# A change to a kernel

A Trainium2 kernel in raw Bass. Each change is traced through the code before it is run; then its result is given, and at the end why.

## The inputs

From the reference program:

~~~python
D_MODEL = 1024
BATCH = 1
SEQ = 256
DEPTH = 2
GRID_W = 64
CTX_LEN = 256
D_FF = ((8 * D_MODEL // 3 + 255) // 256) * 256
HALF_STEP = 0.5
N_MOD = 9
RMS_EPS = 1e-6
NEG_INF = -1e30
CONV_CH = D_MODEL // 4
CONV_K = 3
POOL_CH = D_MODEL // 4
POOL_WINDOWS = (2, 4, 8, 16)
POOL_GROUP = POOL_CH // 4
NA_HEAD_DIM = 64
NA_CH = D_MODEL // 2
NA_HEADS = NA_CH // NA_HEAD_DIM
NA_KH_MAX = 8
NA_KW = 16
NA_QC = 16
NA_KB = NA_QC + NA_KW - 1
D_MIX = CONV_CH + POOL_CH + NA_CH
OFF_B = CONV_CH
OFF_C = 2 * CONV_CH
OFF_P = 3 * CONV_CH
OFF_Q = 3 * CONV_CH + POOL_CH
OFF_K = OFF_Q + NA_CH
OFF_V = OFF_K + NA_CH
D_IN = OFF_V + NA_CH
HEAD_DIM = 64
SWA_Q_HEADS = 8
SWA_KV_HEADS = 2
SWA_WINDOW = 128
SB_HEADS = 8
SB_Q_BLOCK = 128
MOBA_HEADS = 8
MOBA_BLOCK = 256
MOBA_TOPK = 3
MOBA_Q_CHUNK = 16
BRANCH_WIDTH = 512
N_BRANCHES = 3
D_FF_2 = 2816
CONV_WIDTH = 3
ROPE_THETA = 10000.0
D_IN_2 = sum(IN_SIZES)
_drawn_inputs = setup_inputs
def setup_inputs(seed=0):
    out = dict(first_inputs(seed))
    for name, value in second_inputs(seed + 1).items():
        if name != "x":
            out[name + "_2"] = value
    return out
def setup_inputs(seed=0):
    import zlib
    import numpy as np
    out = dict(_drawn_inputs(seed))
    spreads = {}
    factors = {'b_mod': 2.696,
     'norm_g': 3.592,
     'rpb': 8.0,
     'norm_mix_2': 3.762,
     'sinks_2': 7.261,
     'norm_ffn_2': 2.798,
     'conv_b_2': 5.707,
     'norm_final_2': 2.822}
    for name, (base, spread) in spreads.items():
        noise = np.random.default_rng([zlib.crc32(name.encode()), seed]).standard_normal(out[name].shape)
        drawn = base * np.exp(spread * noise) if base else spread * noise
        out[name] = __import__('jax').numpy.asarray(drawn.astype(out[name].dtype))
    for name, factor in factors.items():
        out[name] = (out[name] * factor).astype(out[name].dtype)
    return out
~~~

## The kernel

This version passes the check below. Parts that the changes do not touch are left out, as marked.

~~~python
import concourse.bass as bass
from concourse import mybir
from contextlib import ExitStack
import numpy as np
F32 = mybir.dt.float32
F32R = mybir.dt.float32r
ALU = mybir.AluOpType
ACT = mybir.ActivationFunctionType
AX = mybir.AxisListType
P = 128
D = 1024
KD = D // P
S = 256
DEPTH = 2
DFF = 2816
FT = DFF // P
# ... lines 17 to 19 left out
HD = 64
SCALE = HD ** -0.5
N_IN = 20
N_QKV = 30
N_GATE = 24
SWA_TILES = 6
# ... lines 26 to 29 left out
SLOTS = 4
AHEAD = 3
ROLL = 15 * 31
QUAD = 512
START_QUADS = 4
FINAL_TURNS = {3: (0,), 4: (1, 2), 5: (3,), 6: (4,), 7: (5,)}
FIRST_QUADS = (2, 3, 0, 1)
LAYER_QUADS = 9 * D // QUAD
def constant_table():
# ... lines 39 to 57 stand in the diff
    past = np.where(row[:, None] < row[None, :], 0.0, NEG)
    parts["m_past"] = np.concatenate([past, np.zeros((P, P)), past], 1)
    qcol, kcol = row % 64, np.arange(64)
    start = np.clip(qcol - 8, 0, 48)[:, None]
    ok = (kcol[None, :] >= start) & (kcol[None, :] < start + 16)
    parts["m_near"] = np.where(ok, 3.0e38, NEG)
    t = np.arange(S)
    cnt = np.zeros((P, 2, S))
    for g, w in enumerate((2, 4, 8, 16)):
        lo, hi = np.clip(t - w // 2, 0, S), np.clip(t + w - w // 2, 0, S)
        cnt[HD * (g % 2):HD * (g % 2) + HD, g // 2, :] = 1.0 / (hi - lo).astype(np.float32)
    parts["inv_count"] = cnt.reshape(P, 2 * S)
    at, cols = 0, {}
    for name, a in parts.items():
        cols[name] = (at, at + a.shape[1])
        at += a.shape[1]
    return np.concatenate([a.astype(np.float32) for a in parts.values()], 1), cols
CONSTS, CONST_COLS = constant_table()
FIRST_COLS = CONST_COLS["ident"][1]
# ... lines 77 to 83 left out
def build_program(nc, x, c, ctx, c_ctx, w_mod, b_mod, norm_g, ffn_w_in, ffn_w_out, w_in, conv_w, pool_w,
                  pool_scale, rpb, w_out, final_g, norm_mix_2, w_in_2, b_gate_2, sinks_2, w_branch_2,
                  w_out_2, norm_ffn_2, w_up_2, conv_w_2, conv_b_2, w_down_2, norm_final_2, consts, out):
    K = 1024
    base = 17 * K
    region = {}
    at = base
    for name, size in (("x", 16 * K), ("h", 32 * K), ("g", 40 * K), ("raw", 16 * K), ("hi", 16 * K), ("lo", 16 * K),
                       ("mod", 16 * K), ("bias", 12 * K), ("vt", 9 * K + 256), ("scr", 16 * K)):
        region[name] = at
        at += size
    top = [at]
    def fixed(name, shape, dt, offset):
        return nc.alloc_sbuf_tensor_at(name, shape, dt, offset=offset)
# ... lines 98 to 106 left out
    U = fixed("U", [P, N_IN, 512], F32, region["g"])
# ... lines 108 to 116 left out
    mod_rows = fixed("mod_rows", [P, QUAD], F32, region["mod"] + 4 * K)
    quad_acc = fixed("quad_acc", [P, 2, QUAD], F32, region["mod"] + 4 * K)
    quad_ring = [fixed("quad_ring0", [P, 4, QUAD], F32, region["vt"]), fixed("quad_ring1", [P, 4, QUAD], F32, region["mod"] + 8 * K)]
    quad_first = [fixed("quad_first0", [P, KD, QUAD], F32, region["h"]), fixed("quad_first1", [P, KD, QUAD], F32, region["h"] + 16 * K),
                  fixed("quad_first2", [P, KD, QUAD], F32, region["g"] + 24 * K)]
    X2 = fixed("X2", [P, KD, S], F32, region["x"] + 24 * K)
    gates = fixed("gates", [P, N_GATE, S], F32, region["x"])
    H2_hi = fixed("H2_hi", [P, KD, S], F32R, region["x"] + 32 * K)
    H2_lo = fixed("H2_lo", [P, KD, S], F32R, region["x"] + 40 * K)
    U2 = fixed("U2", [P, N_QKV, S], F32, region["g"])
    merged = fixed("merged", [P, KD, S], F32, region["g"] + 30 * K)
    T2 = fixed("T2", [P, KD, S], F32, region["g"] + 30 * K)
    T_half = [fixed("T_half0", [P, KD, S], F32, region["g"] + 32 * K), fixed("T_half1", [P, KD, S], F32, region["g"] + 8 * K)]
    XG_hi = fixed("XG_hi", [P, KD, S], F32R, region["mod"])
    XG_lo = fixed("XG_lo", [P, KD, S], F32R, region["mod"] + 8 * K)
    spread_copy = fixed("spread_copy", [P, S], F32, region["bias"] + 10 * K)
    G2_hi = fixed("G2_hi", [P, 8, S], F32R, region["g"])
    G2_lo = fixed("G2_lo", [P, 8, S], F32R, region["g"] + 8 * K)
    O_hi = fixed("O_hi", [P, 12, S], F32R, region["mod"])
    O_lo = fixed("O_lo", [P, 12, S], F32R, region["mod"] + 12 * K)
    tokens_out = fixed("tokens_out", [P, 2, D], F32, region["g"] + 16 * K)
# ... lines 138 to 142 left out
    probs_t = fixed("probs_t", [P, 2, 2, 512], F32, region["scr"] + 8 * K)
    sil = fixed("sil", [P, 2, 512], F32, region["scr"])
    g32 = fixed("g32", [P, 2, 512], F32, region["scr"] + 4 * K)
    sq = fixed("sq", [P, 2, 512], F32, region["scr"] + 8 * K)
    sq_sum = fixed("sq_sum", [P, 512], F32, region["scr"] + 12 * K)
    rstd_diag = fixed("rstd_diag", [P, 4, P], F32, region["scr"] + 14 * K)
    sb_z = fixed("sb_z", [P, 4, 2, 384], F32, region["scr"])
# ... lines 150 to 156 stand in the diff
    eps2 = small("eps2", [P, 1])
    gain2 = small("gain2", [P, KD])
    rstd_tok = small("rstd_tok", [P, 4])
    warm = small("warm", [P, 5 + 8 * DEPTH])
    modv = small("modv", [P, 6, 3, KD, 2])
# ... lines 162 to 198 left out
            r += n
    first_pieces = sum(1 for piece in row_pieces if piece[1] == 0)
    def vec(name, index, n=1):
        i = vec_at[name] + index
        return vecs[:, bass.ds(i, n)] if not isinstance(i, int) else vecs[:, i:i + n]
# ... lines 204 to 210 stand in the diff
    STATS = [bank[4], bank[6]]
    MISC, OUT = bank[2], bank[3]
    score2, turn2 = psum[:, 4:6, :], psum[:, 6:8, :]
    BIAS_BANKS = (3, 6, 7)
    def sem(name):
        return nc.alloc_semaphore(name)
    raw_in = [sem(f"raw_in{slot}") for slot in range(SLOTS)]
# ... lines 218 to 228 left out
    acc_free = sem("acc_free")
# ... lines 230 to 273 left out
    misc_read = sem("misc_read")
# ... lines 275 to 286 left out
    o_step = sem("o_step")
    o_done = sem("o_done")
    sb_scores = sem("sb_scores")
    sb_remain = sem("sb_remain")
    sb_scaled = sem("sb_scaled")
    sb_soft = sem("sb_soft")
    sb_diff = sem("sb_diff")
    sb_log = sem("sb_log")
    sb_weight = sem("sb_weight")
# ... lines 296 to 302 stand in the diff
    k_swap_done = sem("k_swap_done")
    merge_step = sem("merge_step")
    final_mul = sem("final_mul")
    final_gain = sem("final_gain")
    final_t = sem("final_t")
# ... lines 308 to 317 left out
        ph = Phase(kind, n, k, width, source, units[0], **more)
        ph.g0 = hidden[0]
        ph.gm0 = hidden[0] - GLU_TILES
        ph.h0 = splits[0] - KD
# ... lines 322 to 327 left out
        before = [p for what, p in plan if what == "gemm"][-1:]
        ph.pend = before[0].quad0 + before[0].n // 4 - 1 if before and before[0].quads else None
# ... lines 330 to 406 left out
        for third, tiles in enumerate(THIRDS):
# ... lines 408 to 414 left out
    for layer in range(DEPTH):
# ... lines 416 to 435 left out
        tiles = (16, 17, 18, 19, 6, 7, 0, 1, 4, 5, 2, 3)
        fill = gemm("fill", 12, KD, width, tile_source(w_in[layer], tiles), moving="h", dst="U", tiles=tiles,
                    widths=(512,) * 4 + (width,) * 8)
        mixed = dict(layer=layer, streams=1 if last else 2, fill=fill)
        plan.append(("mixers", mixed))
        attend = dict(block=1, layer=layer, streams=1 if last else 2, fill=fill, mixed=mixed)
# ... lines 442 to 448 left out
    for layer in range(DEPTH):
        norm("double" if layer == 0 else "plain", gain=("norm_mix", layer * KD))
        gemm("store", SWA_TILES, KD, S, plain_source(w_in_2[layer]), moving="h", dst="U2", f0=0)
        fill = gemm("fill", N_QKV - SWA_TILES + N_GATE, KD, S, plain_source(w_in_2[layer], SWA_TILES * P), moving="h", dst="U2",
                    tiles=tuple(range(SWA_TILES, N_QKV + N_GATE)), widths=(S,) * (N_QKV - SWA_TILES + N_GATE), layer=layer)
        plan.append(("attend", dict(block=2, layer=layer, streams=1, fill=fill)))
# ... lines 455 to 459 left out
             norm_next=n_norm[0])
        norm("plain", gain=("norm_ffn", layer * KD))
        ffn(S, w_up_2[layer], w_down_2[layer], None, True, conv_layer=layer)
    norm("final", gain=("norm_final", 0))
    total = units[0]
    assert quads[0] == DEPTH * LAYER_QUADS
    counts = dict(job=0, masked=0, swa=0, inv=0, pv=0, out=0, vt=0, misc=0, sb=0, rope=0, bias=0)
    all_jobs = []
    def value_step(j, region):
        counts["pv"] += 1
        j["pv"], j["region"], j["out_free"] = counts["pv"], region, counts["out"]
    def out_step(j):
        counts["out"] += 1
        j["out"] = counts["out"]
    def new_job(what, pair, qt, layer):
        swa = what == "swa"
        counts["masked"] += what != "ctx"
        counts["swa"] += swa
        counts["inv"] += 2 if swa else 1
        n = counts["job"]
        counts["job"] += 1
        return dict(n=n, what=what, pair=pair, qt=qt, layer=layer, c0=4 * (n % 4), masked=counts["masked"],
                    swa=counts["swa"], inv=counts["inv"], first=False)
    def add_job(at, j, start, weights, turn, values):
        at(start, "scores", j)
        at(start + weights, "weights", j)
        at(start + turn, "turn", j)
        at(start + values, "values", j)
        if j["what"] != "near" or j["qt"] == 1:
            at(start + values, "out", j)
    IN_TICK = ("values", "sb_values", "weights", "turn", "scores", "sb_scores", "sb_log", "sb_remain", "out", "sb_out",
               "rope_add", "swap", "rope", "turn_v", "bias", "conv_in", "conv_out", "sigmoid", "unit")
    def ordered(ticks):
        return [item for tick in sorted(ticks) for item in sorted(ticks[tick], key=lambda item: IN_TICK.index(item[0]))]
    def block1_items(at_):
        two, layer = at_["streams"] == 2, at_["layer"]
        ticks = {}
        def at(tick, what, arg):
            ticks.setdefault(tick, []).append((what, arg))
        tick = 0
        last_of = {}
        for q in range(at_["fill"].n):
            parts = at_["fill"].more["widths"][q] // S
            for part in range(parts):
                at(tick, "unit", (q, part, parts))
                tick += 1
            last_of[at_["fill"].more["tiles"][q]] = tick - 1
        end = tick
        for j in range(6):
            at(j // 3, "bias", j)
        for j in range(4):
            at(3 + 2 * j, "turn_v", j)
# ... lines 512 to 516 left out
        for m, j in enumerate(jobs):
            if two:
                add_job(at, j, 2 * m, 1, 3, 4)
            else:
                late = m < 7
                add_job(at, j, 2 + 12 * m // 7, 1, 2 + late, 3 + late)
        items = ordered(ticks)
        last_turn = max(i for i, item in enumerate(items) if item[0] == "turn")
        last_value = max(i for i, item in enumerate(items) if item[0] == "values")
        tail = items[last_turn + 1:last_value]
        steps = [("mix_step", k) for k in Y_ORDER]
        items = items[:last_turn] + [("conv_in", None), ("conv_out", None)] + steps[0:1] + [items[last_turn]] + steps[1:2] + \
            [("pooled", None)] + tail + items[last_value:] + steps[2:]
        at_["jobs"] = jobs
        return items
    def block2_items(at_):
        layer = at_["layer"]
        ticks = {}
        def at(tick, what, arg):
# ... lines 536 to 547 stand in the diff
        for m, j in enumerate(jobs):
            add_job(at, j, 3 + 2 * m, 1, 3, 4)
        sb = []
        for pair in range(4):
            z = dict(pair=pair, n=counts["sb"], first=pair == 0)
            counts["sb"] += 1
            sb.append(z)
            at(13 + pair, "sb_scores", z)
            at(17, "sb_log", z)
            at(19 + pair, "sb_remain", z)
            at(21 + pair, "sb_values", z)
            at(21 + pair, "sb_out", z)
        moba = [new_job("moba", pair, 0, layer) for pair in range(4)]
        for m, j in enumerate(moba):
            j["first"] = m == 0
            add_job(at, j, 25 + 4 * m, 2, 3, 4)
        for i, tick in enumerate((42, 44, 48)):
            at(tick, "sigmoid", i)
        at_["jobs"], at_["sb"] = jobs + moba, sb
        return ordered(ticks)
    for kind, ph in plan:
        if kind != "attend":
            continue
        ph["bias0"] = counts["bias"]
        if ph["block"] == 1:
            counts["bias"] += 6
            ph["items"] = block1_items(ph)
        else:
            ph["items"] = block2_items(ph)
        done, seen = [], []
        ph["vt_at"], ph["misc_at"], ph["rope_at"] = {}, {}, {}
        ph["pv0"] = counts["pv"]
        for what, arg in ph["items"]:
# ... lines 581 to 591 left out
                out_step(arg)
            elif what == "scores":
                seen.append(arg["n"])
            elif what == "turn_v":
                ph["vt_at"][arg], ph["misc_at"]["v", arg] = counts["vt"], counts["misc"]
# ... lines 597 to 606 stand in the diff
            all_jobs.append(j)
            j["free_t"] = all_jobs[j["n"] - 2]["pv"] if j["n"] > 1 else 0
        if ph["block"] == 2:
            for z in ph["sb"]:
                z["log0"] = 3 * ph["sb"][0]["n"]
# ... lines 612 to 619 left out
    for kind, ph in plan:
        if kind == "gemm" and ph.kind == "branch":
            ph.more["outs"] = outs
        elif kind == "mixers":
# ... lines 624 to 631 left out
            ph["unit_of"] = {f: ph["fill"].start + q + 1 for q, f in enumerate(ph["fill"].more["tiles"])}
# ... lines 633 to 640 left out
    def stored(at_, tile):
        ph = at_["fill"]
        tiles = ph.more["tiles"]
        return ph.start + (tiles.index(tile) + 1 if tile in tiles else 0)
# ... lines 645 to 647 left out
        what, hp = j["what"], j["pair"]
# ... lines 649 to 691 left out
    def at_least(eng, semaphore, value):
        if isinstance(value, int) and value <= 0:
            return
        eng.wait_ge(semaphore, value)
# ... lines 696 to 699 left out
        if ph.kind in ("glu",) or (m == "h" and ph.more.get("dst") == "U"):
# ... lines 701 to 711 left out
    def _(sp):
# ... lines 713 to 724 left out
        def load(ph, i, u):
            t = ph.start + u + ph.stride * i
            slot = (ph.start + u) % SLOTS
# ... lines 728 to 730 left out
            sp.dma_start(raw[:, slot, 0:kk * cc].rearrange("p (k c) -> p k c", c=cc), weights).then_inc(raw_in[slot], 16)
# ... lines 732 to 738 left out
        for kind, ph in plan:
# ... lines 740 to 767 left out
    def _(act):
        def split_ahead(ph, u, i):
            t = ph.start + u + AHEAD + ph.stride * i
            slot = (ph.start + u + AHEAD) % SLOTS
            if isinstance(t, int) and t >= total:
                return
            act.wait_ge(raw_in[slot], 16 * ((ph.start + u + AHEAD) // SLOTS + 1) + 16 // SLOTS * ph.stride * i)
            at_least(act, acc_done, t - 3)
            act.activation(w_hi[:, slot, :], raw[:, slot, :], ACT.Copy).then_inc(hi_done, 1)
# ... lines 777 to 817 left out
        def high_half(nm, s, k):
            seg = nm["seg"]
            act.wait_ge(n_mul, nm["a0"] + KD * s + k + 1)
            act.activation(H_hi[:, k, s * S:s * S + S], nm["tile"][:, k, :], ACT.Identity,
                           bias=modv[:, seg, 0, k, s:s + 1]).then_inc(h_hi_done, 1)
# ... lines 823 to 846 left out
        def act_gemm(ph):
# ... lines 848 to 865 left out
            def step(i, first, last, n_units=ph.stride):
                for u in range(n_units):
# ... lines 868 to 887 left out
                    elif k == "conv_glu":
# ... lines 889 to 907 left out
                        act.activation(dst[:, u % 2, 0:S], bank[b][:, 0:S], ACT.Identity,
                                       scale=vec("conv_w_2", (layer * 3 + 2) * 2 * FT + f),
                                       bias=vec("conv_b_2", layer * 2 * FT + f)).then_inc(conv0_done, 1)
# ... lines 911 to 940 left out
        def act_norm_stats(nm):
# ... lines 942 to 945 left out
            if nm["kind"] == "first":
                act.wait_ge(tok_sq, 3)
                act.wait_ge(stat_done, 1)
                act.activation(rstd_tok[:, 0:4], row_sum[:, 0:4], ACT.Sqrt, scale=1.0 / D, bias=eps[:, 0:1]).then_inc(rms_done, 1)
# ... lines 950 to 959 left out
        def act_norm(nm):
# ... lines 961 to 976 left out
            if nm["kind"] == "first":
# ... lines 978 to 980 left out
                for k in range(KD):
                    act.wait_ge(n_mul, nm["a0"] + k + 1)
                    for s in range(2):
                        ins = act.activation(H_hi[:, k, s * S:s * S + S], T1[:, k, s * S:s * S + S], ACT.Identity,
                                             bias=modv[:, 0, 0, k, s:s + 1])
# ... lines 986 to 1013 left out
        def act_unit(at_, q, part, parts):
# ... lines 1015 to 1017 left out
            if part == parts - 1:
                f = ph.more["tiles"][q]
# ... lines 1020 to 1024 left out
                elif f < N_QKV:
                    act.activation(U2[:, f, :], src, ACT.Copy).then_inc(acc_free, 1)
                else:
                    act.activation(gates[:, f - N_QKV, :], src, ACT.Identity,
                                   bias=vec("b_gate", at_["layer"] * N_GATE + f - N_QKV)).then_inc(acc_free, 1)
# ... lines 1030 to 1062 left out
        def act_sb_log(z):
            j = z["pair"]
            act.wait_ge(sb_log, z["log0"] + 8 + j)
            act.activation(sb_e[j][:, :, :], sb_e[j][:, :, :], ACT.Ln, bias=ones[:, 0:1]).then_inc(sb_log, 1)
# ... lines 1067 to 1070 left out
        def act_sigmoid(at_, i):
            ph = at_["fill"]
            act.wait_ge(acc_free, ph.start + N_QKV - SWA_TILES + 8 * i + 8)
# ... lines 1074 to 1094 left out
        for kind, ph in plan:
# ... lines 1096 to 1106 left out
    def _(dve):
        def split_ahead(ph, u, i):
            t = ph.start + u + AHEAD + ph.stride * i
            slot = (ph.start + u + AHEAD) % SLOTS
# ... lines 1111 to 1128 left out
        def dve_gains():
            dve.wait_ge(init_copy, n_row_tiles)
            dve.tensor_tensor(gain2[:, :], vec("final_g", 0, KD), vec("norm_mix", 0, KD), ALU.mult).then_inc(gain_done, 1)
# ... lines 1132 to 1135 left out
        def quad_sums(q, to=None):
# ... lines 1137 to 1140 left out
            dve.tensor_reduce(dst, src, AX.X, ALU.add).then_inc(quad_summed, 1)
# ... lines 1142 to 1162 left out
        def quad_fold(q):
# ... lines 1164 to 1168 left out
            dve.tensor_tensor(quad_cols[0:64, 2, :], quad_cols[0:64, 0, :], quad_cols[0:64, 1, :], ALU.add).then_inc(quad_folded, 1)
# ... lines 1170 to 1250 left out
        def spread_raw(ph, u):
# ... lines 1252 to 1254 left out
            dve.tensor_tensor(o, o, spread_copy[:, :], ALU.mult).then_inc(rs_done, 1)
# ... lines 1256 to 1263 left out
        def evict_half(ph, nm, s, u):
# ... lines 1265 to 1270 left out
            dve.scalar_tensor_tensor(X[:, f, cols], o[:, cols], modv[:, ph.more["seg"], 2, f, s:s + 1], X[:, f, cols],
                                     ALU.mult, ALU.add).then_inc(half_free if s == 0 else acc_free, 1)
# ... lines 1273 to 1280 left out
        def scale_half(nm, s, k):
# ... lines 1282 to 1287 left out
            dve.scalar_tensor_tensor(nm["tile"][:, k, :], X[:, k, s * S:s * S + S], modv[:, seg, 1, k, s:s + 1], STATS[s][:, 0:S],
                                     ALU.mult, ALU.mult).then_inc(n_mul, 1)
        def low_half(nm, s, k):
            cols = slice(s * S, s * S + S)
            dve.wait_ge(h_hi_done, nm["h0"] + KD * s + k + 1)
            dve.scalar_tensor_tensor(H_lo[:, k, cols], nm["tile"][:, k, :], modv[:, nm["seg"], 0, k, s:s + 1],
                                     H_hi[:, k, cols].bitcast(F32), ALU.add, ALU.subtract).then_inc(h_lo_done, 1)
# ... lines 1295 to 1324 left out
        def scaled_raw(ph, u):
            t = ph.start + u
            dve.wait_ge(acc_done, t + 1)
            dve.tensor_tensor(U2[:, ph.more["f0"] + u, :], bank[t % 4][:, 0:S], spread_copy[:, :], ALU.mult).then_inc(acc_free, 1)
        def dve_gemm(ph):
# ... lines 1330 to 1339 left out
            def step(i, first, last, n_units=ph.stride):
# ... lines 1341 to 1343 left out
                for u in range(n_units):
# ... lines 1345 to 1356 left out
                    if k == "glu":
                        if v >= 2:
# ... lines 1359 to 1362 left out
                            dve.tensor_tensor(g32[:, v - 2, 0:width], bank[b][:, 0:width], sil[:, v - 2, 0:width],
                                              ALU.mult).then_inc(acc_free, 2)
                    elif k == "conv_glu":
# ... lines 1366 to 1372 left out
                        dve.scalar_tensor_tensor(dst[:, 1:S], bank[b][:, 0:S - 1],
                                                 vec("conv_w_2", (layer * 3 + 1) * 2 * FT + f), dst[:, 1:S],
                                                 ALU.mult, ALU.add).then_inc(conv1_done, 1)
                        dve.wait_ge(conv1_done, m + 1)
                        dve.scalar_tensor_tensor(dst[:, 2:S], bank[b][:, 0:S - 2],
                                                 vec("conv_w_2", layer * 3 * 2 * FT + f), dst[:, 2:S],
                                                 ALU.mult, ALU.add).then_inc(acc_free, 1)
# ... lines 1380 to 1384 left out
                    elif k == "residual":
                        f = 4 * i + u
                        dve.wait_ge(acc_done, t + 1)
                        if ph.more["seg"] is None:
                            dve.tensor_tensor(X2[:, f, :], bank[b][:, 0:S], X2[:, f, :], ALU.add).then_inc(acc_free, 1)
# ... lines 1390 to 1409 left out
                    elif k == "branch":
# ... lines 1411 to 1415 left out
                        if i == 0:
                            dve.tensor_tensor(m, bank[b][:, :], g, ALU.mult).then_inc(acc_free, 1)
                        else:
                            dve.tensor_tensor(tmp, bank[b][:, :], g, ALU.mult).then_inc(acc_free, 1)
                            dve.wait_ge(acc_free, t + 1)
                            dve.tensor_tensor(m, m, tmp, ALU.add).then_inc(merge_step, 1)
# ... lines 1422 to 1437 left out
        def dve_norm_stats(nm):
# ... lines 1439 to 1445 left out
            if nm["kind"] == "double":
                dve.wait_ge(stat_done, nm["set0"] + 1)
                dve.tensor_scalar(rstd_tok[:, 2:4], STAT[:, 0:2], EPS, None, ALU.mult).then_inc(rstd_done, 1)
                dve.wait_ge(rstd_done, nm["root0"] + 1)
                dve.tensor_tensor(rstd_tok[:, 2:4], rstd_tok[:, 2:4], STAT[:, 2:4], ALU.add).then_inc(stat_mixed, 1)
# ... lines 1451 to 1458 left out
        def dve_norm(nm):
# ... lines 1460 to 1474 left out
            if kind == "final":
                dve.wait_ge(rstd_done, nm["root0"] + 1)
                for fh in range(2):
                    dve.wait_ge(final_t, 2)
                    dve.tensor_scalar(tokens_out[:, 0, fh * 512:fh * 512 + 512], bank[4 + fh][:, :], rstd_tok[:, 0:1], None,
                                      ALU.mult).then_inc(final_copy, 1)
                return
            dve.wait_ge(rstd_spread, nm["set0"] + 1)
            if kind == "mod":
                dve.wait_ge(mod_ready, 2 * nm["seg"] + 1)
                seg = nm["seg"]
                for k in range(KD + 2):
                    if k < KD:
                        dve.scalar_tensor_tensor(T1[:, k, 0:S], X[:, k, 0:S], modv[:, seg, 1, k, 0:1], STAT[:, 0:S],
                                                 ALU.mult, ALU.mult).then_inc(n_mul, 1)
                    if k >= 2:
                        dve.wait_ge(h_hi_done, nm["h0"] + k - 1)
                        dve.scalar_tensor_tensor(H_lo[:, k - 2, 0:S], T1[:, k - 2, 0:S], modv[:, seg, 0, k - 2, 0:1],
                                                 H_hi[:, k - 2, 0:S].bitcast(F32), ALU.add, ALU.subtract).then_inc(h_lo_done, 1)
            else:
                dve.tensor_copy(spread_copy[:, :], spread_of(nm)).then_inc(rs_copied, 1)
                for k in range(KD):
# ... lines 1497 to 1505 left out
                    dve.scalar_tensor_tensor(T2[:, k, :], src, gain_of(nm, k), spread_of(nm), ALU.mult, ALU.mult).then_inc(n_mul, 1)
        def dve_renorm():
            for k in range(KD):
                dve.scalar_tensor_tensor(X2[:, k, :], X[:, k, 0:S], vec("final_g", k), STAT[:, 0:S],
                                         ALU.mult, ALU.mult).then_inc(final_mul, 1)
        def dve_conv_in(mx):
# ... lines 1512 to 1514 left out
            dve.tensor_tensor(U[:, 0:2, 0:w], U[:, 4:6, 0:w], U[:, 0:2, 0:w], ALU.mult).then_inc(mix_dve, 1)
            for j in range(2):
# ... lines 1517 to 1519 left out
                dve.scalar_tensor_tensor(y[:, :, 1:S], z[:, :, 0:S - 1], vec("conv_w", layer * 6 + j), y[:, :, 1:S],
                                         ALU.mult, ALU.add).then_inc(mix_dve, 1)
                dve.wait_ge(mix_dve, d0 + 2 * j + 2)
                dve.scalar_tensor_tensor(y[:, :, 0:S - 1], z[:, :, 1:S], vec("conv_w", layer * 6 + 4 + j), y[:, :, 0:S - 1],
                                         ALU.mult, ALU.add).then_inc(mix_dve, 1)
        def dve_conv_out(mx):
# ... lines 1526 to 1529 left out
            dve.tensor_tensor(y, y, U[:, 2:4, 0:w], ALU.mult).then_inc(mix_dve, 1)
# ... lines 1531 to 1541 left out
        def dve_bias(at_, j):
            near = table("m_near").unsqueeze(1).to_broadcast([P, 8, 64])
# ... lines 1544 to 1546 left out
                              ALU.min).then_inc(bias_done, 1)
        def dve_turn_v(at_, j):
            w = P * (4 if at_["block"] == 1 else 2 * len(vt_tiles(at_, j)))
            dve.wait_ge(vt_t, at_["vt_at"][j] + 1)
            dve.tensor_copy(vt[:, vt_col(at_, j):vt_col(at_, j) + w], MISC[:, 0:w]).then_inc(misc_read, 1)
# ... lines 1552 to 1566 stand in the diff
            dve.tensor_copy(k_swap[HD:P, :], U2[0:HD, 4, :]).then_inc(k_swap_done, 1)
            if at_["layer"] == 0:
                dve.wait_ge(s_small, 16 + 64 * DEPTH)
                dve.tensor_scalar(sink[:, :], sink[:, :], -1.0, None, ALU.mult).then_inc(sink_neg, 1)
                dve.wait_ge(sink_neg, 1)
        def dve_scores(at_, j):
            n, c0, what, pair = j["n"], j["c0"], j["what"], j["pair"]
            dve.wait_ge(sc_done, n + 1)
            if what == "near":
# ... lines 1576 to 1578 left out
                dve.tensor_tensor(score2[:, :, 0:S], score2[:, :, 0:S],
                                  bias_t[:, 2 * pair:2 * pair + 2, rr:rr + 4, :].rearrange("p h r k -> p h (r k)"),
                                  ALU.add).then_inc(mask_done, 1)
# ... lines 1582 to 1586 left out
            else:
                mask = table("m_band" if what == "swa" else "m_causal").unsqueeze(1).to_broadcast([P, 2, 384])
                dve.scalar_tensor_tensor(score2[:, :, 0:384], score2[:, :, 0:384], SCALE, mask, ALU.mult, ALU.add) \
# ... lines 1590 to 1654 left out
        def dve_attend(at_):
            for what, arg in at_["items"]:
                if what == "unit":
                    q, part, parts = arg
# ... lines 1659 to 1690 left out
        for kind, ph in plan:
# ... lines 1692 to 1707 left out
    def _(pool):
# ... lines 1709 to 1714 left out
        def pool_w_load(layer):
            for g in range(4):
                lo = HD * (g % 2)
                pool.dma_start(pool_bd[lo:lo + HD, g // 2, lo:lo + HD], pool_w[layer, g]).then_inc(s_small, 16)
# ... lines 1719 to 1725 left out
        def square_sum(r, width):
            nm = norms[r]
            at_least(pool, stat_done, nm["set0"])
            for k in range(1, KD - 1):
# ... lines 1730 to 1732 left out
                pool.tensor_tensor(sq_sum[:, 0:width], sq[:, 0, 0:width] if k == 1 else sq_sum[:, 0:width],
                                   sq[:, k % 2, 0:width], ALU.add).then_inc(sq_added, 1)
        def square_sum_halves(nm):
# ... lines 1736 to 1742 left out
            for s in range(2):
                cols = slice(s * S, s * S + S)
                for k in range(4, KD - 1):
                    pool.wait_ge(sq_done, nm["sq0"] + 4 * s + k + 1)
                    pool.wait_ge(sq_added, nm["add0"] + 3 * s + k - 1)
                    pool.tensor_tensor(sq_sum[:, cols], sq_sum[:, cols], sq[:, k % 2, cols], ALU.add).then_inc(sq_added, 1)
# ... lines 1749 to 1772 left out
        def pool_mixers(mx):
# ... lines 1774 to 1781 left out
            for s in range(streams):
# ... lines 1783 to 1786 left out
                ic = table("inv_count").rearrange("p (j t) -> p j t", t=S)
                src, dst = pool_a, pool_b
                for g, (left, right, lo_, hi_) in enumerate(((1, 0, 1, 280), (1, 1, 2, 279), (2, 2, 4, 277), (4, 4, 8, 272))):
                    step(pool.tensor_tensor(dst[:, :, lo_:hi_], src[:, :, lo_ - left:hi_ - left],
                                           src[:, :, lo_ + right:hi_ + right], ALU.add))
                    rows_ = slice(HD * (g % 2), HD * (g % 2) + HD)
                    step(pool.tensor_tensor(pool_c[rows_, s, g // 2, :], dst[rows_, g // 2, pad:pad + S], ic[rows_, g // 2, :],
                                           ALU.mult))
# ... lines 1795 to 1805 stand in the diff
                pool.wait_ge(mod_ready, 1)
                pool_w_load(0)
                bias_load(0)
            elif kind in ("plain", "double"):
                for k in range(KD):
                    pool.wait_ge(h_hi_done, nm["h0"] + k + 1)
                    pool.tensor_tensor(H2_lo[:, k, :], T2[:, k, :], H2_hi[:, k, :].bitcast(F32), ALU.subtract).then_inc(h_lo_done, 1)
        for kind, ph in plan:
            if kind == "gemm" and ph.kind != "fill":
# ... lines 1815 to 1819 left out
            elif kind == "attend":
                if ph["block"] == 1:
                    if ph["layer"] + 1 < DEPTH:
                        pool.wait_ge(max_done, ph["jobs"][-1]["n"] + 1)
                        pool.wait_ge(mix_pe, 4)
# ... lines 1825 to 1833 stand in the diff
            used = min(P, n_rows - tile * P)
            if tile >= 2:
                pe.wait_ge(init_copy, tile - 1)
            pe.transpose(bank[4 + tile % 2][:, 0:used], rows_in[0:used, tile, :], ident[0:used, 0:used]).then_inc(init_t, 1)
        def pe_tokens():
# ... lines 1839 to 1841 left out
            for q in range(8):
# ... lines 1843 to 1846 left out
                for f in range(4):
                    ins = pe.transpose(bank[q % 4][:, f * P:f * P + P], tokens_in[:, tb, (4 * h + f) * P:(4 * h + f) * P + P], ident)
# ... lines 1849 to 1854 left out
        def pe_quad(q, half, weights):
            at_least(pe, quad_rows, q)
# ... lines 1857 to 2170 left out
        def pe_unit(at_, q, part, parts):
            ph = at_["fill"]
# ... lines 2173 to 2178 left out
            for k in range(KD // parts * part, KD // parts * (part + 1)):
# ... lines 2180 to 2184 left out
            if part == parts - 1:
                ins.then_inc(acc_done, 1)
        def pe_bias(at_, j):
            if j == 0:
                pe.wait_ge(s_tables, 16)
                pe.wait_ge(s_bias, 16 * 16 * (at_["layer"] + 1))
                pe.wait_ge(acc_free, at_["fill"].start)
# ... lines 2192 to 2194 left out
            pe.matmul(bank[BIAS_BANKS[j % 3]][:, :], table("turn"), flat[:, 512 * j:512 * j + 512], start=True, stop=True) \
              .then_inc(bias_pe, 1)
        def pe_turn_v(at_, j):
            src = U if at_["block"] == 1 else U2
            tiles = vt_tiles(at_, j)
            pe.wait_ge(acc_free, stored(at_, tiles[-1]))
            at_least(pe, misc_read, at_["misc_at"]["v", j])
            col = 0
            for tile in tiles:
                for tb in range(4 if at_["block"] == 1 else 2):
# ... lines 2205 to 2215 stand in the diff
            if at_["block"] == 1:
                pe.wait_ge(acc_free, stored(at_, 8 + pair))
            elif what == "swa":
                pe.wait_ge(rope_dve, max(at_["rope_at"][pair], at_["rope_at"][4]))
                pe.wait_ge(k_swap_done, j["layer"] + 1)
            else:
                pe.wait_ge(rope_dve, max(at_["rope_at"][18 + pair], at_["rope_at"][22 + pair]))
# ... lines 2223 to 2228 left out
            for q0, a, b, k0 in segs:
                for e in range(2):
                    rows_ = slice(HD * e, HD * e + HD)
                    if at_["block"] == 1:
                        q, kk = U[rows_, 8 + pair, q0:q0 + P], U[rows_, 12 + pair, k0:k0 + b - a]
                    elif what == "swa":
                        q = U2[rows_, pair, q0:q0 + P]
                        kk = (U2[rows_, 4, 0:b - a] if pair // 2 == e else k_swap[rows_, 0:b - a])
                    else:
                        q, kk = U2[rows_, 18 + pair, q0:q0 + P], U2[rows_, 22 + pair, 0:b - a]
                    ins = pe.matmul(score2[:, e, a:b], q, kk, start=True, stop=True)
            ins.then_inc(sc_done, 1)
        def pe_turn(at_, j):
            n, what = j["n"], j["what"]
            pe.wait_ge(p_ready, n + 1)
            at_least(pe, pt_copy, n)
# ... lines 2245 to 2256 left out
        def pe_values(at_, j):
# ... lines 2258 to 2261 left out
            if what == "near":
                q = j["qt"] * P
                steps = [(pair * 512 + kb * P, kb * P, kb * P + P, q, q + P) for kb in range(4)]
                pe.wait_ge(misc_read, at_["misc_at"]["v", pair] + 1)
            elif what == "ctx":
                steps = [(pair * 512 + (2 + kb) * P, kb * S, kb * S + S, 0, S) for kb in range(2)]
                pe.wait_ge(misc_read, at_["misc_at"]["v", pair] + 1)
            elif what == "swa":
                steps = [(0, 0, S, 0, S), (P, S, 384, P, S)]
                pe.wait_ge(misc_read, at_["misc_at"]["v", 0] + 1)
            else:
                steps = [((5 + pair) * S, 0, S, 0, S), ((5 + pair) * S + P, S, 384, P, S)]
                pe.wait_ge(misc_read, at_["misc_at"]["v", 3 + pair // 2] + 1)
# ... lines 2275 to 2280 left out
        def pe_sb_scores(at_, z):
            j = z["pair"]
            pe.wait_ge(acc_free, max(stored(at_, 6 + j), stored(at_, 10 + j)))
# ... lines 2284 to 2287 left out
            for a, b, k0, q0 in ((0, S, 0, 0), (S, 384, P, P)):
                for e in range(2):
                    rows_ = slice(HD * e, HD * e + HD)
                    ins = pe.matmul(score2[:, e, a:b], U2[rows_, 10 + j, k0:k0 + P], U2[rows_, 6 + j, q0:q0 + b - a],
                                    start=True, stop=True)
            ins.then_inc(sb_scores, 1)
        def pe_sb_remain(at_, z):
# ... lines 2295 to 2299 left out
            for e in range(2):
                x_ = sb_e[z["pair"]][:, e, :]
                pe.matmul(turn2[:, e, 0:S], tri, x_[:, 0:S], start=True, stop=False)
                pe.matmul(turn2[:, e, P:S], ones[:, :], x_[:, S:384], start=False, stop=True)
                ins = pe.matmul(turn2[:, e, S:384], tri, x_[:, S:384], start=True, stop=True)
            ins.then_inc(sb_remain, 1)
        def pe_sb_values(at_, z):
            j = z["pair"]
            pe.wait_ge(sb_weight, z["n"] + 1)
            at_least(pe, o_done, z["out_free"])
            pe.wait_ge(misc_read, at_["misc_at"]["v", 1 + j // 2] + 1)
            o = out_cols(z)
            for i, (v0, a, b, q0, q1) in enumerate((((1 + j) * S, 0, S, 0, S), ((1 + j) * S + P, S, 384, P, S))):
                for e in range(2):
                    ins = pe.matmul(o[HD * e:HD * e + HD, q0:q1], vt[:, v0 + HD * e:v0 + HD * e + HD], sb_z[:, j, e, a:b],
                                    start=i == 0, stop=i == 1)
            ins.then_inc(pv_done, 1)
        def pe_attend(at_):
            if at_["block"] == 2:
                pe.wait_ge(acc_free, at_["fill"].start)
            for what, arg in at_["items"]:
                if what == "unit":
                    pe_unit(at_, *arg)
                elif what == "bias":
# ... lines 2324 to 2331 stand in the diff
                    pe_turn(at_, arg)
                elif what == "values":
                    pe_values(at_, arg)
                elif what == "sb_scores":
                    pe_sb_scores(at_, arg)
# ... lines 2337 to 2344 left out
        for kind, ph in plan:
# ... lines 2346 to 2349 left out
            elif kind == "gemm" and ph.kind != "fill":
# ... lines 2351 to 2374 left out
~~~

## The check

Each version is built for the chip and then run in the instruction-level simulator with its race detector on. The run must end, and the outputs must be finite and agree with the reference within bounds. A version can fail by a data race, a semaphore race, a deadlock, NaN or inf, wrong values, a read of memory that it has not written, or a refusal by the build. The simulator fills memory that was never written with NaN and refuses most reads of bytes that still belong to an earlier tile. The race detector takes semaphore waits and drains, with what follows from them, as order. Queue order serves between TensorE's matmuls and transposes, except in the row-tile case below; on another engine it does not order a compute instruction's write after an earlier compute instruction's read, whatever the distance. It also counts as data races, when nothing orders them, two engines on one PSUM bank and 32-partition quadrant, reads included; two matmuls from different row tiles of one tiling mode into one bank and quadrant; and two Pool instructions in which different Q7 cores both read or both write the same 16 partitions, the cores being counted from each operand's start partition. A wait on an engine's compute instruction covers its earlier compute instructions. Most reads of SBUF or PSUM bytes last written under another tensor's name are refused, padding included.

## Change 1, to the kernel above

~~~diff
--- before.py
+++ after.py
@@ -39,19 +39,12 @@
     parts = {}
     row = np.arange(P)
     parts["ident"] = np.eye(P)
-    rot = np.zeros((P, P))
-    for m in range(P):
-        if m % HD < HD // 2:
-            rot[m + HD // 2, m] = -1.0
-        else:
-            rot[m - HD // 2, m] = 1.0
-    parts["rot"] = rot
     parts["turn"] = (row[:, None] // 64 * 64 + 63 - row[:, None] % 64 == row[None, :]).astype(float)
     parts["tri"] = (row[:, None] >= row[None, :]).astype(float)
     inv = (np.float32(10000.0) ** (-np.arange(0, HD, 2, dtype=np.float32) / np.float32(HD))).astype(np.float32)
     ang = np.arange(S, dtype=np.float32)[None, :] * inv[row % (HD // 2)][:, None]
     parts["cos"] = np.cos(ang.astype(np.float32))
-    parts["sin"] = np.sin(ang.astype(np.float32))
+    parts["sin"] = np.sin(ang.astype(np.float32)) * np.where(row % HD < HD // 2, -1.0, 1.0)[:, None]
     causal = np.where(row[None, :] <= row[:, None], 0.0, NEG)
     parts["m_causal"] = np.concatenate([causal, np.zeros((P, P)), causal], 1)
     parts["m_band"] = np.concatenate([causal, np.where(row[None, :] > row[:, None], 0.0, NEG), causal], 1)
@@ -150,7 +143,7 @@
     sb_e = [fixed(f"sb_e{j}", [P, 2, 384], F32, region["scr"] + 12 * K if j == 3 else region["g"] + (30 + 3 * j) * K)
             for j in range(4)]
     k_swap = fixed("k_swap", [P, S], F32, region["bias"] + 8 * K)
-    rope_t = fixed("rope_t", [P, 2, S], F32, region["bias"] + 9 * K)
+    rope_t = fixed("rope_t", [P, 4, 2, S], F32, region["bias"])
     const = small("const", [P, CONSTS.shape[1]])
     ones = small("ones", [P, P])
     eps = small("eps", [P, 1])
@@ -204,7 +197,7 @@
     def table(name):
         a, b = CONST_COLS[name]
         return const[:, a:b]
-    ident, rot, tri = table("ident"), table("rot"), table("tri")
+    ident, tri = table("ident"), table("tri")
     psum = nc.alloc_psum_tensor("psum", [P, 8, 512], F32)
     bank = [psum[:, b, :] for b in range(8)]
     STAT = bank[4]
@@ -296,7 +289,8 @@
     c_ready = sem("c_ready")
     mix_pool = sem("mix_pool")
     mix_split = sem("mix_split")
-    rope_pe = sem("rope_pe")
+    rope_in = [sem(f"rope_in{i}") for i in range(4)]
+    rope_sin = sem("rope_sin")
     rope_dve = sem("rope_dve")
     rope_pool = sem("rope_pool")
     gate_done = sem("gate_done")
@@ -536,12 +530,12 @@
             ticks.setdefault(tick, []).append((what, arg))
         for q in range(at_["fill"].n):
             at(q, "unit", (q, 0, 1))
-        for tick, tiles in ((0, (4,)), (1, (0, 1)), (2, (2, 3)), (17, (18, 19)), (20, (22, 23)), (24, (20, 21)), (26, (24, 25))):
+        for tick, tiles in ((0, (0, 1)), (1, (4,)), (2, (2, 3)), (17, (18, 19)), (20, (22, 23)), (24, (20, 21)), (26, (24, 25))):
             r = dict(tiles=tiles, r=counts["rope"])
             counts["rope"] += 1
             at(tick, "rope", r)
             at(tick + 1, "rope_add", r)
-        at(1, "swap", None)
+        at(2, "swap", None)
         for tick, j in ((4, 0), (11, 1), (14, 2), (25, 3), (28, 4)):
             at(tick, "turn_v", j)
         jobs = [new_job("swa", pair, 0, layer) for pair in range(4)]
@@ -597,10 +591,8 @@
                 counts["vt"] += 1
                 counts["misc"] += 1
             elif what == "rope":
-                ph["misc_at"]["r", arg["r"]] = counts["misc"]
                 for tile in arg["tiles"]:
                     ph["rope_at"][tile] = arg["r"] + 1
-                counts["misc"] += 1
         assert done == sorted(done) and seen == sorted(seen)
         ph["outs"] = counts["out"]
         for j in ph["jobs"]:
@@ -1552,15 +1544,14 @@
         def dve_rope(at_, r):
             w = len(r["tiles"])
             sin = table("sin").unsqueeze(1).to_broadcast([P, w, S])
-            dve.wait_ge(rope_pe, r["r"] + 1)
-            at_least(dve, rope_dve, r["r"])
-            dve.tensor_tensor(rope_t[:, 0:w, :], MISC[:, 0:w * S].rearrange("p (f t) -> p f t", t=S), sin, ALU.mult) \
-               .then_inc(misc_read, 1)
+            turned = rope_t[:, r["r"] % 4, 0:w, :]
+            dve.wait_ge(rope_in[r["r"] % 4], 64 * (r["r"] // 4 + 1))
+            dve.tensor_tensor(turned, turned, sin, ALU.mult).then_inc(rope_sin, 1)
         def dve_rope_add(at_, r):
             w, t0 = len(r["tiles"]), r["tiles"][0]
             dve.wait_ge(rope_pool, r["r"] + 1)
-            dve.wait_ge(misc_read, at_["misc_at"]["r", r["r"]] + 1)
-            dve.tensor_tensor(U2[:, t0:t0 + w, :], U2[:, t0:t0 + w, :], rope_t[:, 0:w, :], ALU.add).then_inc(rope_dve, 1)
+            dve.wait_ge(rope_sin, r["r"] + 1)
+            dve.tensor_tensor(U2[:, t0:t0 + w, :], U2[:, t0:t0 + w, :], rope_t[:, r["r"] % 4, 0:w, :], ALU.add).then_inc(rope_dve, 1)
         def dve_swap(at_):
             dve.wait_ge(rope_dve, at_["rope_at"][4])
             dve.tensor_copy(k_swap[0:HD, :], U2[HD:P, 4, :])
@@ -1795,11 +1786,26 @@
                     src, dst = dst, src
                 step(pool.tensor_tensor(pool_c[:, s, :, :], pool_c[:, s, :, :], U[:, 6:8, a:a + S], ALU.subtract))
                 assert n[0] == mx["q_pool"][s]
+        def pool_rope_turn(at_, r):
+            w, t0 = len(r["tiles"]), r["tiles"][0]
+            pool.wait_ge(acc_free, at_["fill"].start - SWA_TILES + r["tiles"][-1] + 1)
+            at_least(pool, rope_dve, r["r"] - 3)
+            for a, b in ((0, 32), (32, 0), (64, 96), (96, 64)):
+                pool.dma_start(rope_t[a:a + 32, r["r"] % 4, 0:w, :], U2[b:b + 32, t0:t0 + w, :]).then_inc(rope_in[r["r"] % 4], 16)
         def pool_rope(r):
             w, t0 = len(r["tiles"]), r["tiles"][0]
             cos = table("cos").unsqueeze(1).to_broadcast([P, w, S])
-            pool.wait_ge(rope_pe, r["r"] + 1)
+            pool.wait_ge(rope_in[r["r"] % 4], 64 * (r["r"] // 4 + 1))
             pool.tensor_tensor(U2[:, t0:t0 + w, :], U2[:, t0:t0 + w, :], cos, ALU.mult).then_inc(rope_pool, 1)
+        def pool_attend(at_):
+            ropes = [arg for what, arg in at_["items"] if what == "rope"]
+            for r in ropes[0:3]:
+                pool_rope_turn(at_, r)
+            for r in ropes[0:3]:
+                pool_rope(r)
+            for r in ropes[3:]:
+                pool_rope_turn(at_, r)
+                pool_rope(r)
         def pool_norm(nm):
             kind, width = nm["kind"], nm.get("width", S)
             if kind == "first":
@@ -1825,9 +1831,7 @@
                         pool_w_load(ph["layer"] + 1)
                         bias_load(ph["layer"] + 1)
                 else:
-                    for what, arg in ph["items"]:
-                        if what == "rope":
-                            pool_rope(arg)
+                    pool_attend(ph)
     @blk.tensor
     def _(pe):
         def pe_vectors(tile):
@@ -2205,11 +2209,6 @@
                     ins = pe.transpose(MISC[:, col:col + P], src[:, tile, tb * P:tb * P + P], ident)
                     col += P
             ins.then_inc(vt_t, 1)
-        def pe_rope(at_, r):
-            w, t0 = len(r["tiles"]), r["tiles"][0]
-            pe.wait_ge(acc_free, stored(at_, r["tiles"][-1]))
-            at_least(pe, misc_read, at_["misc_at"]["r", r["r"]])
-            pe.matmul(MISC[:, 0:w * S], rot, U2[:, t0:t0 + w, :], start=True, stop=True).then_inc(rope_pe, 1)
         def pe_scores(at_, j):
             n, pair, what = j["n"], j["pair"], j["what"]
             at_least(pe, exp_done, n)
@@ -2324,8 +2323,6 @@
                     pe_bias(at_, arg)
                 elif what == "turn_v":
                     pe_turn_v(at_, arg)
-                elif what == "rope":
-                    pe_rope(at_, arg)
                 elif what == "scores":
                     pe_scores(at_, arg)
                 elif what == "turn":
~~~

### Trace

1. The diff, in order.
- constants: `rot` goes; `sin` gets the sign −1 on rows with `row % 64 < 32`.
- `rope_t`: from `[P, 2, S]` at bias+9K to `[P, 4, 2, S]` at bias+0.
- `rot` slice dropped.
- semaphores: `rope_pe` becomes `rope_in[0..3]` and `rope_sin`.
- block 2 items: ticks 0 and 1 trade tiles (0,1) and (4,); swap goes to tick 2.
- `counts["misc"]` is no longer raised by ropes.
- `dve_rope`, `dve_rope_add`: multiply in place in a slot, wait on the new semaphores.
- Pool: `pool_rope_turn` (four SBUF-to-SBUF DMAs), `pool_rope`, `pool_attend`.
- PE: `pe_rope` and its dispatch go.

2. Does the DMA turn match the old matmul? The old output row m is −U2[m+32] for m%64<32 and U2[m−32] otherwise. The DMAs fill rows 0..31 from 32..63, 32..63 from 0..31, 64..95 from 96..127 and 96..127 from 64..95. With the signed `sin` the products are equal. `ident` stays first, so `FIRST_COLS` is unchanged. The mathematics holds.

3. Semaphore counts. Each turn issues four DMAs of 16, and the wait is `64 * (r//4 + 1)`: r=0 waits 64 on slot 0, r=4 waits 128 on slot 0, r=13 waits 256 on slot 1. The Trainium skill's DMA page says only the full count means that all data landed, and that in-flight DMAs sharing a semaphore can fill one another's count. Here every wait needs the total of all issued, and r+4 is issued only after `rope_dve >= r+1`, which follows the waits for r. No early pass is possible.

4. Does Pool write U2 while a DMA still reads it? `pool_rope` waits for `rope_in` first, so the DMA reads are done. The source: `acc_free >= start - 6 + tile + 1`; tile 1 gives start−4, tile 19 gives start+14, which is fill unit q=13. `scaled_raw` increments per tile, and PE enters attend only at `acc_free >= start`. The source is ordered as far as printed lines show.

5. Deadlock? Pool turns r=0,1,2, then their cos products, then r=3..6. r=3 needs unit 13, while DVE asks at tick 17. r=4 needs unit 17, asked at tick 20. r=5 needs `rope_dve >= 2`, r=6 needs 3. The swap at tick 2 follows the `rope_add` of r=1 by `IN_TICK`, and `rope_at[4]` is 2. First scores come at tick 3. No cycle.

6. MISC: with ropes gone, only `turn_v` raises `counts["misc"]` and only `dve_turn_v` increments `misc_read` in attend. The counts agree.

7. Bytes of the new `rope_t`: 4·2·256·4 = 8192, so bias+0 to bias+8K. Slot 0 is 0–2K, slot 1 2–4K, slot 2 4–6K, slot 3 6–8K. `k_swap` at 8K and `spread_copy` at 10K are clear. What else lies there? `mod` is 16K long and `bias` follows it. `O_lo` is `[P, 12, S]` at mod+12K: 12K bytes, ending at mod+24K = bias+8K. So `O_lo` tiles 4..11 lie exactly on bias+0..8K, all of `rope_t`. The old `rope_t` at bias+9K was beyond it.

8. Is `O_lo` live while ropes run? Its twelve tiles match the 4 swa, 4 sb and 4 moba pairs. Attend has `out` and `sb_out` items in the fill, and `pe_sb_values` waits for `o_done` before reusing the output bank. The bodies that write `O_hi`/`O_lo` are in left-out lines, as is the tile order; the order swa, sb, moba follows the U2 layout. The old placement, with `k_swap` starting at the very end of `O_lo`, agrees with outputs being stored while attend still uses its scratch.

9. Run layer 0. swa outs at ticks 7, 9, 11, 13 go to tiles 0..3, at mod+12K..16K, clear. The sb outs come at ticks 21..24 for tiles 4..7, bias+0..4K, slots 0 and 1. r=4 (slot 0) is multiplied at tick 20 and added at tick 21. `IN_TICK` puts `sb_out` before `rope_add`, so an `O_lo` tile 4 store on DVE falls between them on bytes 0–1K of slot 0. The add waits only for `rope_pool` and `rope_sin`, neither of which covers that store.

10. r=5 (slot 1, 2–4K): Pool issues its DMAs once `acc_free` reaches unit 15 and `rope_dve >= 2`, both true before tick 21, after Pool's own cos product of r=4. DVE waits `rope_in[1]` only at tick 24. The sb outs at ticks 23 and 24 store tiles 6 and 7 in 2–4K before that wait. Nothing printed orders the DMA write against those stores. The `acc_free` and `rope_dve` waits look back to old events, not to outs.

11. Layer 1: r=7..13 use slots 3,0,1,2,3,0,1. r=12 (slot 0, tick 24) and r=13 (slot 1, tick 26) have their DMAs allowed by `rope_dve >= 9` and `>= 10`, long before the sb outs at ticks 21..24. The same overlap returns, so slot rotation does not save it. Could another tile order escape? With the sb outputs in the last third, they would fall on slots 2 and 3, meeting r=6's DMA in slot 2. Only with sb in the first third would these outs miss; then the swa outs of ticks 7..13 would leave results in slots that later ropes overwrite.

12. Legality: SBUF-to-SBUF copies of one dtype on the Pool queue, partitions taken from dim 0 only, 32 rows each; nothing refused. DVE has `rope_t` and `sin` both starting at partition 0.

13. Weighing. Turn, counts and queue order hold. The fault is the new home of `rope_t` on `O_lo`, whose stores run in the same phase as ropes 4..6 and 11..13. The accesses are unordered between the Pool-queue DMAs or the DVE rope operations and the output stores, so a data race is the likeliest first report. A refused read of bytes last written under `O_lo` stands next, at the add of r=4; wrong values would follow otherwise. The remaining doubt is the unseen body of the output step.

Verdict before the run: it fails with a data race (chance of passing: 10 in 100).

### Result

The version failed with a data race.

~~~text
RaceCondition: Single-core race (core 0)
READ(rope_t_105) without proper synchronization with prior op WRITE(O_lo_86) which is DVE instruction #1981, but this READ is only synchronized with DVE instructions through #1980.
Prior Instruction I-10668 : DVE TensorTensor wait:S[o_step]>=17 out=[dt.float32r@O_lo_86_set+1024:[[3072, 128], [1, 256]]] in=[dt.float32@psum_set+1536:[[4096, 128], [1, 256]], dt.float32@O_hi_85_set+1024:[[3072, 128], [1, 256]]] op=AluOpType.subtract  update:S[o_done]++1
Current Instruction I-10671 : DVE TensorTensor wait:S[rope_sin]>=5 out=[dt.float32@U2_75_set+5632:[[7680, 128], [1, 512]]] in=[dt.float32@U2_75_set+5632:[[7680, 128], [1, 512]], dt.float32@rope_t_105_set:[[2048, 128], [1, 512]]] op=AluOpType.add  update:S[rope_dve]++1
~~~

## Trying a fix

Step 9 found this: the message's O_lo write at +1024 is tile 4's store, and its rope_t read at offset 0, waiting for rope_sin>=5, is the add of r=4 in slot 0. The four slots get 8K that no output store touches during attend.

~~~diff
--- before.py
+++ after.py
@@ -144,5 +144,5 @@
             for j in range(4)]
     k_swap = fixed("k_swap", [P, S], F32, region["bias"] + 8 * K)
-    rope_t = fixed("rope_t", [P, 4, 2, S], F32, region["bias"])
+    rope_t = fixed("rope_t", [P, 4, 2, S], F32, region["x"] + 16 * K)
     const = small("const", [P, CONSTS.shape[1]])
     ones = small("ones", [P, P])
~~~

At x+16K to x+24K the slots clear O_lo, X2 and H2. They share bytes with gates 16 to 23, first written at fill unit 40. PE's moba scores at tick 33 already wait for r=6's add, and acc_done carries that order to ACT. In layer 1, acc_free covers the branch reads. The risk is a left-out tensor or wait on those bytes, so passing is likely but not certain. Chance of passing: 83 in 100.

The patched version passed the check.

The run confirms that the slots at x+16K to x+24K meet no output store and no other unordered access; the patched version was not run on a chip. The patch cures the fault. All four slots moved, so the DMA of r=5 and layer 1 are mended too. It gives up nothing of the change and adds no wait, but gates 16 to 23 now rely on r=6's add preceding fill unit 40.

## Why change 1 failed

The deciding offsets are in the code, and the rule is that two buffers must not share bytes while both have live data there. Offsets given by hand let them overlap, so placement or order (waits or drains, with what follows from them) has to keep them apart. Before the change placement did, since the scratch lay past the last output byte. A chip would be harmed, since the store destroys the product before the add takes it; the missing wait is only what the checker reports. Neither version was run on a chip.

The trace in hindsight. The forecast was right, and step 9 decided it. The byte sums of step 7, the waits of step 3 and the slots of step 11 recount correctly. Steps 8 and 9 rested on left-out output bodies for the tile order and for DVE as the storing engine; the message settles both for tile 4. The second fault, the DMA of r=5 against tiles 6 and 7 (steps 10 and 11, layer 1 included), was not reported, and its tile numbers still rest on left-out lines; the patched version lacks it, since no slot lies on `O_lo` any more.

To carry over. When a scratch buffer is enlarged and moved to a new offset, add up in bytes every fixed buffer that can reach the new bytes, those that run past their own region's end included, and compare the ticks at which each overlapping slot and tile are live.
